# Filler identity transposes on the tensor engine around the adaLN sums, the first input units and the layer-norm transposes

A Trainium2 kernel in raw Bass, reviewed for correctness before it was run.

## The reference

~~~python
import jax, jax.numpy as jnp
from jax import lax
import numpy as np
D_MODEL = 2048
BATCH = 1
SEQ = 256
DEPTH = 2
CHUNK = 64
N_EVEN = (DEPTH + 1) // 2
N_ODD = DEPTH // 2
POOL_WIDTH = D_MODEL // 2
POOL_WINDOWS = (2, 4, 8, 16)
POOL_GROUP = POOL_WIDTH // len(POOL_WINDOWS)
GLA_HEADS = 4
GLA_DV = (D_MODEL // 2) // GLA_HEADS
GLA_DK = GLA_DV // 2
GLA_GATE_RANK = 16
GLA_TAU = 16.0
OFF_Q = POOL_WIDTH
OFF_K = OFF_Q + GLA_HEADS * GLA_DK
OFF_V = OFF_K + GLA_HEADS * GLA_DK
OFF_R = OFF_V + GLA_HEADS * GLA_DV
OFF_LR = OFF_R + GLA_HEADS * GLA_DV
P_AB = OFF_LR + GLA_GATE_RANK
MIX_AB = POOL_WIDTH + GLA_HEADS * GLA_DV
ATT_HEADS = 16
ATT_HEAD_DIM = D_MODEL // ATT_HEADS
ATT_PAST_CHUNKS = 8
REL_CLIP = 256
FFN_DIM = 5504
CONV_WIDTH = 3
ALPHA = (2.0 * DEPTH) ** 0.25
BETA = (8.0 * DEPTH) ** -0.25
LN_EPS = 1e-5
kernel_name = "hybrid_pool_gla_chunkattn_deepnorm_adaln"
def layer_norm(x, g, b):
    xf = x.astype(jnp.float32)
    mu = jnp.mean(xf, axis=-1, keepdims=True)
    var = jnp.mean(jnp.square(xf - mu), axis=-1, keepdims=True)
    return ((xf - mu) * lax.rsqrt(var + LN_EPS)).astype(x.dtype) * g + b
def multiscale_pool(u, w_pool, pool_scale):
    S_ = u.shape[1]
    uf = u.astype(jnp.float32)
    cs = jnp.cumsum(uf, axis=1)
    t = jnp.arange(1, S_ + 1, dtype=jnp.float32)
    outs = []
    for gi, w in enumerate(POOL_WINDOWS):
        sl = slice(gi * POOL_GROUP, (gi + 1) * POOL_GROUP)
        cs_g = cs[:, :, sl]
        lagged = jnp.pad(cs_g[:, :S_ - w, :], ((0, 0), (w, 0), (0, 0)))
        count = jnp.minimum(t, float(w))[None, :, None]
        d = (cs_g - lagged) / count - uf[:, :, sl]
        outs.append(jnp.einsum('bsc,cd->bsd', d.astype(u.dtype), w_pool[gi]))
    return jnp.concatenate(outs, axis=-1) * pool_scale
def gla_chunked(q, k, v, log_a):
    B_, S_, H, DK = q.shape
    DV = v.shape[-1]
    nc = S_ // CHUNK
    def blocks(t):
        return t.astype(jnp.float32).reshape(B_, nc, CHUNK, H, t.shape[-1]).transpose(1, 0, 3, 2, 4)
    qb = blocks(q) * (DK ** -0.5)
    kb, vb, gb = blocks(k), blocks(v), blocks(log_a)
    b = jnp.cumsum(gb, axis=3)
    b_last = b[:, :, :, -1:, :]
    q_dec = qb * jnp.exp(b)
    k_inv = kb * jnp.exp(-b)
    k_dec = kb * jnp.exp(b_last - b)
    causal = jnp.tril(jnp.ones((CHUNK, CHUNK), dtype=bool))
    scores = jnp.where(causal, jnp.einsum('nbhid,nbhjd->nbhij', q_dec, k_inv), 0.0)
    o_intra = jnp.einsum('nbhij,nbhjv->nbhiv', scores, vb)
    decay = jnp.exp(b_last)
    def step(state, inp):
        q_n, k_n, v_n, decay_n = inp
        o_inter = jnp.einsum('bhid,bhdv->bhiv', q_n, state)
        state = decay_n[:, :, 0, :, None] * state + jnp.einsum('bhjd,bhjv->bhdv', k_n, v_n)
        return state, o_inter
    state0 = jnp.zeros((B_, H, DK, DV), jnp.float32)
    _, o_inter = lax.scan(step, state0, (q_dec, k_dec, vb, decay))
    o = o_intra + o_inter
    return o.transpose(1, 0, 3, 2, 4).reshape(B_, S_, H, DV)
def even_mixer(u, w_in, w_gate_lr, b_gate, gla_norm_g, w_pool, pool_scale, w_out):
    B_, S_, _ = u.shape
    z = u @ w_in
    q = z[..., OFF_Q:OFF_K].reshape(B_, S_, GLA_HEADS, GLA_DK)
    k = z[..., OFF_K:OFF_V].reshape(B_, S_, GLA_HEADS, GLA_DK)
    v = z[..., OFF_V:OFF_R].reshape(B_, S_, GLA_HEADS, GLA_DV)
    r = z[..., OFF_R:OFF_LR]
    gate_pre = z[..., OFF_LR:] @ w_gate_lr + b_gate
    log_a = (jax.nn.log_sigmoid(gate_pre.astype(jnp.float32)) / GLA_TAU).reshape(B_, S_, GLA_HEADS, GLA_DK)
    o = gla_chunked(q, k, v, log_a)
    mu = jnp.mean(o, axis=-1, keepdims=True)
    var = jnp.mean(jnp.square(o - mu), axis=-1, keepdims=True)
    o = ((o - mu) * lax.rsqrt(var + LN_EPS)).reshape(B_, S_, GLA_HEADS * GLA_DV).astype(u.dtype)
    y_b = jax.nn.silu(r) * (o * gla_norm_g)
    y_a = multiscale_pool(z[..., :POOL_WIDTH], w_pool, pool_scale)
    return jnp.concatenate([y_a, y_b], axis=-1) @ w_out
def chunk_band_attention(q, k, v, rel_bias):
    B_, S_, H, dh = q.shape
    nc = S_ // CHUNK
    pad = ATT_PAST_CHUNKS * CHUNK
    band = pad + CHUNK
    kp = jnp.pad(k, ((0, 0), (pad, 0), (0, 0), (0, 0)))
    vp = jnp.pad(v, ((0, 0), (pad, 0), (0, 0), (0, 0)))
    qi = jnp.arange(CHUNK)[:, None]
    kj = jnp.arange(band)[None, :]
    rel = jnp.clip(pad + qi - kj, -REL_CLIP, REL_CLIP) + REL_CLIP
    bias = rel_bias[:, rel].astype(jnp.float32)
    scale = dh ** -0.5
    def one_chunk(n):
        start = n * CHUNK
        q_n = lax.dynamic_slice_in_dim(q, start, CHUNK, axis=1)
        k_n = lax.dynamic_slice_in_dim(kp, start, band, axis=1)
        v_n = lax.dynamic_slice_in_dim(vp, start, band, axis=1)
        s = jnp.einsum('blhd,bjhd->bhlj', q_n, k_n).astype(jnp.float32) * scale + bias
        s = jnp.where(kj >= pad - start, s, -1e30)
        p = jax.nn.softmax(s, axis=-1).astype(v.dtype)
        return jnp.einsum('bhlj,bjhd->blhd', p, v_n)
    out = lax.map(one_chunk, jnp.arange(nc))
    return out.transpose(1, 0, 2, 3, 4).reshape(B_, S_, H * dh)
def odd_mixer(u, w_qkv, rel_bias, w_o):
    B_, S_, _ = u.shape
    qkv = (u @ w_qkv).reshape(B_, S_, 3, ATT_HEADS, ATT_HEAD_DIM)
    attn = chunk_band_attention(qkv[:, :, 0], qkv[:, :, 1], qkv[:, :, 2], rel_bias)
    return attn @ w_o
def conv_ffn(u, w_up, conv_w, conv_b, w_down):
    S_ = u.shape[1]
    h = u @ w_up
    a, g = h[..., :FFN_DIM], h[..., FFN_DIM:]
    gp = jnp.pad(g, ((0, 0), (CONV_WIDTH - 1, 0), (0, 0)))
    gc = conv_b
    for i in range(CONV_WIDTH):
        gc = gc + gp[:, i:i + S_, :] * conv_w[i]
    return (jax.nn.gelu(gc) * a) @ w_down
def setup_inputs(seed: int = 0) -> dict:
    key = jax.random.key(seed)
    ks = jax.random.split(key, 20)
    D = D_MODEL
    def nrm(k, shape, scale):
        return jax.random.normal(k, shape, jnp.float32) * scale
    return {
        "x": nrm(ks[0], (BATCH, SEQ, D), 1.0),
        "c": nrm(ks[1], (BATCH, D), 1.0),
        "w_ada": nrm(ks[2], (DEPTH, D, 6 * D), 0.2 * D ** -0.5),
        "b_ada": nrm(ks[3], (DEPTH, 6 * D), 0.01),
        "ln_g": 1.0 + nrm(ks[4], (DEPTH, 2, D), 0.02),
        "ln_b": nrm(ks[5], (DEPTH, 2, D), 0.02),
        "w_in_ab": nrm(ks[6], (N_EVEN, D, P_AB), D ** -0.5),
        "w_gate_lr": nrm(ks[7], (N_EVEN, GLA_GATE_RANK, GLA_HEADS * GLA_DK), GLA_GATE_RANK ** -0.5),
        "b_gate": nrm(ks[8], (N_EVEN, GLA_HEADS * GLA_DK), 0.1),
        "gla_norm_g": 1.0 + nrm(ks[9], (N_EVEN, GLA_HEADS * GLA_DV), 0.02),
        "w_pool": nrm(ks[10], (N_EVEN, len(POOL_WINDOWS), POOL_GROUP, POOL_GROUP), POOL_GROUP ** -0.5),
        "pool_scale": 1.0 + nrm(ks[11], (N_EVEN, POOL_WIDTH), 0.02),
        "w_out_ab": nrm(ks[12], (N_EVEN, MIX_AB, D), BETA * MIX_AB ** -0.5),
        "w_qkv": nrm(ks[13], (N_ODD, D, 3 * D), D ** -0.5),
        "rel_bias": nrm(ks[14], (N_ODD, ATT_HEADS, 2 * REL_CLIP + 1), 0.5),
        "w_o": nrm(ks[15], (N_ODD, D, D), BETA * D ** -0.5),
        "w_up": nrm(ks[16], (DEPTH, D, 2 * FFN_DIM), D ** -0.5),
        "conv_w": nrm(ks[17], (DEPTH, CONV_WIDTH, FFN_DIM), CONV_WIDTH ** -0.5),
        "conv_b": nrm(ks[18], (DEPTH, FFN_DIM), 0.02),
        "w_down": nrm(ks[19], (DEPTH, FFN_DIM, D), BETA * FFN_DIM ** -0.5),
    }
def reference(x, c, w_ada, b_ada, ln_g, ln_b, w_in_ab, w_gate_lr, b_gate, gla_norm_g, w_pool,
              pool_scale, w_out_ab, w_qkv, rel_bias, w_o, w_up, conv_w, conv_b, w_down):
    cond = jax.nn.silu(c)
    for l in range(DEPTH):
        mod = (cond @ w_ada[l] + b_ada[l])[:, None, :]
        sh1, sc1, g1, sh2, sc2, g2 = jnp.split(mod, 6, axis=-1)
        u = x * (1.0 + sc1) + sh1
        if l % 2 == 0:
            e = l // 2
            y = even_mixer(u, w_in_ab[e], w_gate_lr[e], b_gate[e], gla_norm_g[e],
                           w_pool[e], pool_scale[e], w_out_ab[e])
        else:
            o = l // 2
            y = odd_mixer(u, w_qkv[o], rel_bias[o], w_o[o])
        x = layer_norm(ALPHA * x + (1.0 + g1) * y, ln_g[l, 0], ln_b[l, 0])
        u = x * (1.0 + sc2) + sh2
        y = conv_ffn(u, w_up[l], conv_w[l], conv_b[l], w_down[l])
        x = layer_norm(ALPHA * x + (1.0 + g2) * y, ln_g[l, 1], ln_b[l, 1])
    return x
_drawn_inputs = setup_inputs
def setup_inputs(seed=0):
    import zlib
    import numpy as np
    out = dict(_drawn_inputs(seed))
    spreads = {}
    factors = {'b_ada': 5.477,
     'w_gate_lr': 3.425,
     'b_gate': 8.0,
     'gla_norm_g': 8.0,
     'pool_scale': 8.0,
     'conv_b': 8.0}
    for name, (base, spread) in spreads.items():
        noise = np.random.default_rng([zlib.crc32(name.encode()), seed]).standard_normal(out[name].shape)
        drawn = base * np.exp(spread * noise) if base else spread * noise
        out[name] = __import__('jax').numpy.asarray(drawn.astype(out[name].dtype))
    for name, factor in factors.items():
        out[name] = (out[name] * factor).astype(out[name].dtype)
    return out
~~~

## The kernel before

This version passed the check below.

Parts that the change does not touch are left out, as marked.

~~~python
import concourse.bass as bass
from concourse import mybir
from contextlib import ExitStack
D = 2048
S = 256
P = 128
F = 5504
KT = D // P
NT = S // P
NCOL = 512
UNIT = 2048
CH = 64
POOL_W = D // 2
WINDOWS = (2, 4, 8, 16)
PG = POOL_W // len(WINDOWS)
GH, GDV, GDK, GRANK, GTAU = 4, 256, 128, 16, 16.0
OFF_Q = POOL_W
OFF_K = OFF_Q + GH * GDK
OFF_V = OFF_K + GH * GDK
OFF_R = OFF_V + GH * GDV
OFF_LR = OFF_R + GH * GDV
AH, AD = 16, 128
REL = 256
DEPTH = 2
ALPHA = (2.0 * DEPTH) ** 0.25
EPS = 1e-5
FT = F // P
FT_A = 20
FT_B = FT - FT_A
NEG = -1e30
RAW_SLOTS, HL_SLOTS, ADA_SLOTS, ADA_FIRST = 4, 2, 4, 8
CONST_COLS = 2 * P
BAND = 3 * P
def plan():
    four = (4, 4, 4, 4)
    phases = []
    for layer in range(DEPTH):
        if layer % 2 == 0:
            phases += [(layer, "in", 8, four), (layer, "out", 4, four)]
        else:
            phases += [(layer, "qkv", 12, four), (layer, "o", 4, four)]
        phases += [(layer, "up_a", FT_A // 2, four), (layer, "down_a", 4, (4, 4, 4, 4, 2, 2)),
                   (layer, "up_b", FT_B // 2 + 1, four), (layer, "down_b", 4, (4, 4, 4, 4, 4, 3))]
    out, unit, chunk = {}, 0, 0
    for layer, name, chunks, kts in phases:
        out[layer, name] = dict(chunks=chunks, kts=kts, n=len(kts), unit=unit, chunk=chunk)
        unit += chunks * len(kts) - (2 if name == "up_b" else 0)
        chunk += chunks
    return out
Q, K, V0, V1, R0, R1, P0, P1 = 2, 3, 4, 5, 6, 7, 0, 1
IN_ORDER = [(Q, 0), (K, 0), (V0, 0), (Q, 1), (K, 1), (V0, 1)]
IN_ORDER += [(c, g) for c in (V1, R0, R1, P0, P1) for g in (0, 1)]
IN_ORDER += [(Q, 2), (K, 2), (Q, 3), (K, 3)]
IN_ORDER += [(c, g) for c in (R0, R1, P0, P1, V0, V1) for g in (2, 3)]
PART_CHUNKS = [Q, K, V0, V1, R0, R1, P0, P1]
PART_BANKS = {c: 2 * (n % 3) for n, c in enumerate(PART_CHUNKS[:6])} | {P0: 0, P1: 2}
PART_SLOT = {IN_ORDER.index((c, 1)): n for n, c in enumerate(PART_CHUNKS)}
FULL_CHUNKS = [Q, K, R0, R1, P0, P1, V0, V1]
FULL_BANKS = {c: 2 * (n % 2) for n, c in enumerate(FULL_CHUNKS)}
FULL_SLOT = {IN_ORDER.index((c, 3)): n for n, c in enumerate(FULL_CHUNKS)}
IN_UNITS, FRONT_UNITS = 32, 48
OUT_ORDER = [(c, j) for c in (0, 1, 2) for j in (0, 1)] + [(c, j) for c in (0, 1, 2) for j in (2, 3)]
OUT_ORDER += [(3, j) for j in range(4)]
OUT_BANKS = (0, 2, 4, 0)
OUT_LAST = {IN_UNITS + OUT_ORDER.index((c, 3)): c for c in range(4)}
LR_SLOT, GATE_SLOT = 17, 19
HEAD_S1 = {21 + h: h for h in range(GH)}
HEAD_S2 = {30 + h: h for h in range(GH)}
HEAD_S3 = {31 + h: h for h in range(GH)}
POOL_MEAN = {26: (0, 1), 28: (2, 3)}
POOL_MAP = {27: (0, 1), 29: (2, 3)}
Y_B_T = {36: (4, 5), 37: (6, 7)}
UP_ORDER = [(0, 0), (1, 0), (0, 1), (1, 1), (2, 0), (2, 1)] + [(c, j) for j in (2, 3) for c in (0, 1, 2)]
UP_BANKS = (2, 0, 6)
UP_END = {UP_ORDER.index((c, 3)): c for c in range(3)}
QKV_FIRST = [(c, j) for j in range(4) for c in (0, 1)]
QKV_UNITS, ATT_UNITS = 48, 64
QKV_COLS = [4 * s + g for g in range(4) for s in range(3)]
O_ORDER = [(0, 0), (0, 1), (0, 2), (1, 0), (1, 1), (1, 2), (0, 3), (1, 3)] + [(c, j) for c in (2, 3) for j in range(4)]
O_LAST = {c: QKV_UNITS + O_ORDER.index((c, 3)) for c in range(4)}
HEAD_SLOT = [12 * (h // 4) + 8 + (h % 4) * (2 if h < 12 else 1) for h in range(AH)]
SLOT_T = {a: h for h, a in enumerate(HEAD_SLOT)}
SLOT_S = {a + 1: h for h, a in enumerate(HEAD_SLOT)}
SLOT_PT = {a + 3: h for h, a in enumerate(HEAD_SLOT)}
SLOT_PV = {a + 4: h for h, a in enumerate(HEAD_SLOT)}
ADA_PAIRS = [(0, 0, g) for g in range(4)] + [(0, 2, n) for n in range(2)] + [(0, 3, g) for g in range(4)]
ADA_PAIRS += [(0, 5, n) for n in range(2)] + [(1, 0, g) for g in range(4)] + [(1, 3, g) for g in range(2)]
ADA_PAIRS += [(1, 2, n) for n in range(2)] + [(1, 3, g) for g in (2, 3)] + [(1, 5, n) for n in range(2)]
LATE_PAIRS = (8, 9)
UP_PIECES = {0: {1: (2, 3), 5: (4, 5), 8: (6, 7)}, 1: {1: (2, 3), 2: (4, 5), 3: (6, 7)}}
AFTER_UP = {0: 8, 1: 22}
def ada_plan():
    PH = plan()
    at = {}
    def fill(m, first, counts):
        left = [(m + k, r) for k in range(sum(counts) // KT) for r in range(KT)]
        for s, n in enumerate(counts):
            at[first + s] = at.get(first + s, []) + left[:n]
            left = left[n:]
        assert not left
    fill(1, -1, [4] * 4)
    fill(2, 3, [3, 3, 3, 3, 2, 2])
    fill(3, 9, [3, 3, 3, 3, 2, 2])
    fill(4, 15, [2, 2, 3, 2, 2, 3, 2, 2, 3, 2, 2, 3, 2, 2, 2, 1, 1, 1, 1, 2, 4, 4, 3, 3, 1, 3, 1, 3, 1, 1])
    first = PH[0, "up_a"]["unit"]
    fill(8, first - 3, [2, 2, 0, 3, 3, 3, 3])
    fill(9, first + 4, [5, 5, 6])
    for m, layer in ((10, 0), (22, 1)):
        first = PH[layer, "up_a"]["unit"]
        fill(m, first + 16, [1, 2, 1] * 4)
        fill(m + 1, first + 28, [1, 2, 1] * 4)
    first = PH[0, "down_a"]["unit"] + 3
    for m in range(12, 16):
        fill(m, first + KT * (m - 12), [1] * KT)
    fill(16, first + 64, [1, 1, 1, 2, 1, 1, 1, 1, 1, 2, 1, 1, 1, 1])
    fill(17, first + 78, [1, 2, 1] * 4)
    first = PH[1, "qkv"]["unit"]
    for n, m in enumerate((18, 19, 20, 21)):
        fill(m, first + (4, 18, 32, 45)[n], [1, 2, 1] * 4)
    ends = {m: max(s for s in at if (m, KT - 1) in at[s]) for m in range(1, len(ADA_PAIRS))}
    sum_at = {m: s + 2 for m, s in ends.items()}
    sum_at |= {m: ends[m] + 1 for m in LATE_PAIRS} | {1: 2, 2: 12, 3: 16, 6: 39}
    sums, number = {}, {(0, 0): 0}
    for m in range(1, len(ADA_PAIRS)):
        for k in range(2 if ADA_PAIRS[m][1] in (2, 5) else 1):
            sums.setdefault(sum_at[m] + k, []).append((m, k))
            number[m, k] = len(number)
    assert [r for s in sorted(at) for r in at[s]] == [(m, r) for m in range(1, len(ADA_PAIRS)) for r in range(KT)]
    return at, sums, number
def build(nc, A, out):
    f32, f32r, i32 = mybir.dt.float32, mybir.dt.float32r, mybir.dt.int32
    ALU = mybir.AluOpType
    ACT = mybir.ActivationFunctionType
    AX = mybir.AxisListType
    PH = plan()
    ctx = ExitStack()
    with ctx:
        used = [2048]
        def region(size):
            at = used[0]
            used[0] += (size + 31) // 32 * 32
            return at
        def place(name, shape, at, dt=f32):
            return nc.alloc_sbuf_tensor_at(name, shape, dt, offset=at)
        raw = place("w_raw", [P, RAW_SLOTS, UNIT], region(RAW_SLOTS * UNIT * 4))
        whi = place("w_hi", [P, HL_SLOTS, UNIT], region(HL_SLOTS * UNIT * 4), f32r)
        wlo = place("w_lo", [P, HL_SLOTS, UNIT], region(HL_SLOTS * UNIT * 4), f32r)
        ada_w = place("ada_w", [P, ADA_SLOTS, 2 * NCOL], region(ADA_SLOTS * 2 * NCOL * 4))
        ada_acc = place("ada_acc", [P, 2 * NCOL], region(2 * NCOL * 4))
        r_gate = region(D * 4)
        gate = place("gate", [P, D], r_gate)
# ... lines 152 to 202 left out
        def cst(i):
            return consts[:, i * P:(i + 1) * P]
        ident, ones = cst(0), cst(1)
        sum_inc, sum_suf = sums_in[:, 0:P], sums_in[:, P:2 * P]
        C_CONV = 2 * 96
        C_POOL = C_CONV + DEPTH * 4 * FT
        C_NORM = C_POOL + 8
        C_LNG = C_NORM + 8
        C_LNB = C_LNG + 64
# ... lines 212 to 221 left out
        bank = [ctx.enter_context(nc.psum_tensor(f"bank{i}", [P, NCOL], f32)) for i in range(8)]
        T = bank[4:6]
        ada_p = bank[6]
        def att_o(h):
            return bank[7] if h < 12 else T[0]
        sems = {}
        def sem(name):
            if name not in sems:
                sems[name] = ctx.enter_context(nc.semaphore(name))
# ... lines 231 to 253 left out
        U_FIRST, U_MIX, U_LN, U_ATT = 0, 8, {0: 16, 1: 24, 2: 48}, 32
        T_MIX, T_LN = 0, {0: 8, 1: 16, 2: 24}
# ... lines 256 to 267 left out
        H_LAYER = FT_A // 2 + FT_B // 2 + 1
        Y0 = {(0, "out"): 0, (0, "down_a"): 4, (0, "down_b"): 8, (1, "o"): 12, (1, "down_a"): 16,
              (1, "down_b"): 20}
        ADA_ROWS, ADA_SUMS, SUM_NO = ada_plan()
        ATT_U = PH[1, "qkv"]["unit"]
# ... lines 273 to 276 left out
        GATE_NO = {(0, 2): 1, (0, 5): 2, (1, 2): 3, (1, 5): 4}
        ROW_SRC = 15
# ... lines 279 to 418 left out
        def _(act):
# ... lines 420 to 438 left out
            def hid_out(key):
                def tail(c):
# ... lines 441 to 445 left out
                    for t in range(NT):
                        ins = nc.scalar.activation(g_tok[:, t, 0:width], bank[b + t][:, 0:width], ACT.Copy)
                    ins.then_inc(acc_free, 1)
                return tail
            act.dma_start(rows[0:96, 0:DEPTH, :], A["b_ada"].rearrange("l (r c) -> r l c", c=P)
                          ).then_inc(sem("b_ada_in"), 16)
            act.wait_ge(sem("c_T"), 1)
            nc.scalar.activation(silu_c[:, :], bank[2][:, 0:KT], ACT.Silu).then_inc(sem("silu_c"), 1)
            def x_piece(v):
                act.wait_ge(sem("xT_full"), v + 1)
                nc.scalar.activation(xT[:, 2 * v:2 * v + 2, :], bank[7].rearrange("p (k s) -> p k s", k=2), ACT.Copy
                                     ).then_inc(sem("xT_out"), 1)
            def u_piece(v):
# ... lines 459 to 486 left out
            for s in range(FRONT_UNITS):
# ... lines 488 to 493 left out
                if s in PART_SLOT:
# ... lines 495 to 497 left out
                    for t in range(NT):
                        ins = nc.scalar.activation(z[:, t, c * NCOL:(c + 1) * NCOL], bank[PART_BANKS[c] + t][:, :],
                                                   ACT.Copy)
                    ins.then_inc(sem("z_part"), 1)
# ... lines 502 to 510 left out
                if s == LR_SLOT + 1:
                    act.wait_ge(sem("lr_one"), 1)
                    act.wait_ge(sem("lr"), 1)
                    nc.scalar.activation(lrT[0:GRANK, :], bank[7][0:GRANK, 0:S], ACT.Copy).then_inc(sem("lr_out"), 1)
                if s == GATE_SLOT:
                    act.wait_ge(sem("gate_pre"), 1)
# ... lines 517 to 552 left out
                for v in Y_B_T.get(s, ()):
                    mix_piece(v, bank[7 - v % 2], C_NORM + 2 * (v - 4))
            def ln_sd(s):
                act.wait_ge(sem("ln_var"), s + 1)
# ... lines 557 to 652 left out
            for u in range(ATT_UNITS):
# ... lines 654 to 657 left out
                if u in (6, 7) or 8 <= u < QKV_UNITS and u % 4 == 3:
# ... lines 659 to 661 left out
                    for t in range(NT):
                        ins = nc.scalar.activation(qkv[:, t, at:at + NCOL], bank[2 * (c % 2) + t][:, :], ACT.Copy)
                    ins.then_inc(acc_free, 1)
                if u in SLOT_T:
# ... lines 666 to 697 left out
        def _(dve):
# ... lines 699 to 766 left out
            def y_out(key, first, stats, banks=(0, 2, 0, 2), ends=None):
                ph = PH[key]
                def tail(c):
# ... lines 770 to 772 left out
                    for t in range(NT):
                        ins = nc.vector.tensor_tensor(y_tmp[:, t, :], bank[banks[c] + t][:, :], gate[:, cs], ALU.mult)
                    ins.then_inc(acc_free, 1)
                    dve.wait_ge(acc_free, ph["chunk"] + c + 3)
# ... lines 777 to 907 left out
            dve.wait_ge(sem("rows_T"), 1)
            nc.vector.tensor_copy(cols[:, 0:C_CONV], bank[0][:, 0:C_CONV]).then_inc(sem("cols_in"), 1)
            dve.wait_ge(sem("cols_in"), 1)
            ada_evac(0, 0)
# ... lines 912 to 930 left out
            def gla_norm(h):
                dve.wait_ge(sem("gla_o"), h + 1)
                for t in range(NT):
                    ins = nc.vector.bn_stats(gbn[:, t * GH + h, :], bank[7][:, t * GDV:(t + 1) * GDV])
                link(ins)
                for t in range(NT):
# ... lines 937 to 939 left out
                for t in range(NT):
                    ins = nc.vector.scalar_tensor_tensor(
                        z[:, t, OFF_Q + h * GDV:OFF_Q + (h + 1) * GDV], bank[7][:, t * GDV:(t + 1) * GDV],
                        gmv[:, t * GH + h, 0:1], z[:, t, OFF_R + h * GDV:OFF_R + (h + 1) * GDV],
                        ALU.subtract, ALU.mult)
# ... lines 945 to 948 left out
            for s in range(FRONT_UNITS):
# ... lines 950 to 960 left out
                if s == 5:
                    dve.wait_ge(sem("rows_T"), 2)
                    nc.vector.tensor_copy(cols[:, C_CONV:n_cols], bank[7][:, 0:n_cols - C_CONV]
                                          ).then_inc(sem("cols_in"), 1)
                if s == 12:
# ... lines 966 to 970 left out
                if s in FULL_SLOT:
# ... lines 972 to 976 left out
                    for t in range(NT):
                        ins = nc.vector.tensor_tensor(z[:, t, cs], z[:, t, cs], bank[FULL_BANKS[c] + t][:, :], ALU.add)
                    ins.then_inc(sem("z_done"), 1)
                if s - 1 in POOL_MAP:
# ... lines 981 to 1026 left out
            for u in range(ATT_UNITS):
# ... lines 1028 to 1039 left out
                if u in SLOT_PT:
                    h = SLOT_PT[u]
                    dve.wait_ge(sem("att_pT"), h + 1)
                    nc.vector.tensor_copy(probT[:, h % 2, :], bank[7][:, 0:3 * P]).then_inc(sem("att_pT_out"), 1)
                if 1 <= u < 4:
                    ln_lo(1, 2 * u)
# ... lines 1046 to 1049 left out
                if u < ATT_UNITS - 1:
                    lo_unit(ATT_U + u + 2)
                if u in SLOT_S:
                    h = SLOT_S[u]
                    dve.wait_ge(sem("att_exp"), h + 1)
                    nc.vector.reciprocal(rinv[:, h % 2, :], rsum[:, h % 2, :]).then_inc(sem("att_rinv"), 1)
                if u in SLOT_PV:
                    h = SLOT_PV[u]
                    cs = slice(h * AD, (h + 1) * AD)
                    dve.wait_ge(u_hi_done, U_ATT + h + 1)
                    nc.vector.tensor_tensor(att_hi[:, :, D + h * AD:D + (h + 1) * AD],
                                            att_o(h)[:, 0:S].rearrange("p (t s) -> p t s", t=NT),
                                            att_hi[:, :, cs].bitcast(f32), ALU.subtract).then_inc(u_ready, 1)
                if u < 4:
                    ln_affine(1, u)
                beside(ATT_U + u)
            layer_norm(2, False, unit_no((1, "up_a"), 0, 1))
            mlp(1)
            layer_norm(3, True)
        @block.gpsimd
        def _(pool):
            srcs = [A[name][l] if w is None else A[name][l, w] for l in range(DEPTH)
                    for name, w in (("conv_w", 0), ("conv_w", 1), ("conv_w", 2), ("conv_b", None))]
            for i, src in enumerate(srcs + [A["pool_scale"][0], A["gla_norm_g"][0]]):
                pool.dma_start(rows[0:src.shape[0] // P, 2 + i, :], src.rearrange("(r c) -> r c", c=P)
                               ).then_inc(sem("rows_in"), 16)
            for i, name in enumerate(("ln_g", "ln_b")):
                for l in range(DEPTH):
                    pool.dma_start(rows[32 * l:32 * l + 32, 12 + i, :], A[name][l].rearrange("w (r c) -> (w r) c", c=P)
                                   ).then_inc(sem("rows_in"), 16)
            pool.wait_ge(sem("toep_in"), 16)
            nc.gpsimd.memset(toep[0:CH, :, 0:CH], NEG).then_inc(sem("toep_mask"), 1)
        @block.tensor
        def _(pe):
            def unit(u, parts, u_of, first, last, banks, after=None, late=None):
                pe.wait_ge(w_hi, u + 1)
                if after is not None:
                    pe.wait_ge(u_ready, after)
                def h_at(kt, t):
                    return u_of[0][:, kt, t * P:(t + 1) * P] if u_of else att_hi[:, t, kt * AD:(kt + 1) * AD]
                def l_at(kt, t):
                    return u_of[1][:, kt, t * P:(t + 1) * P] if u_of else att_hi[:, t, D + kt * AD:D + (kt + 1) * AD]
                width = UNIT // (8 if len(parts) == 8 else 4)
                slot = u % HL_SLOTS
                for n, (k, kt) in enumerate(parts):
                    if late is not None and kt == late[0]:
                        pe.wait_ge(h_lo, late[1])
                    w = whi[:, slot, k * width:(k + 1) * width]
                    for t in range(NT):
                        nc.tensor.matmul(banks[t][:, 0:width], h_at(kt, t), w,
                                         start=first and n == 0, stop=False)
                        ins = nc.tensor.matmul(banks[t][:, 0:width], l_at(kt, t), w,
                                               start=False, stop=False)
                ins.then_inc(wh_used, 1)
                pe.wait_ge(w_lo, u + (RAW_SLOTS + 1))
                for n, (k, kt) in enumerate(parts):
                    w = wlo[:, slot, k * width:(k + 1) * width]
                    for t in range(NT):
                        ins = nc.tensor.matmul(banks[t][:, 0:width], h_at(kt, t), w,
                                               start=False, stop=last and n == len(parts) - 1)
                ins.then_inc(w_used, 1)
            def ada_sum(m, k):
                acc = acc_of(m)
                pe.wait_ge(a_step, m * KT + (A0 + KT))
                pe.wait_ge(a_out, SUM_NO[m, k] + 1)
                p = sum_bank(m)
                if ADA_PAIRS[m][1] in (2, 5):
                    ins = nc.tensor.matmul(ada_p[:, :], ones, acc[:, k * NCOL:(k + 1) * NCOL], start=True, stop=True)
                else:
                    for q in range(8):
                        ins = nc.tensor.matmul(p[:, q:q + 1], acc[:, q * P:(q + 1) * P], ones[:, 0:1],
                                               start=True, stop=True)
                ins.then_inc(a_sum, 1)
            def beside(s):
                for m, k in ADA_SUMS.get(s, ()):
                    ada_sum(m, k)
            def chunks(key, lo, hi, u_of=(uhi, ulo), mid=None, late=None):
                ph = PH[key]
                start = [sum(ph["kts"][:j]) for j in range(ph["n"])]
                for c in range(lo, hi):
                    small = key[1] == "up_b" and c == 11
                    n = 2 if small else ph["n"]
                    third = key[1] == "up_a" and c == 3
                    pe.wait_ge(acc_free, ph["chunk"] + (c if third else c + 1))
                    banks = bank[2 * (c % 2):2 * (c % 2) + 2]
                    for j in range(n):
                        k0, kn = (8 * j, 8) if small else (start[j], ph["kts"][j])
                        unit(unit_no(key, c, j), [(k, k0 + k) for k in range(kn)], u_of, j == 0, j == n - 1, banks,
                             None, late)
                        if third and j < 2:
                            mid(2 + j)
                        elif j == 0 and mid:
                            mid(c)
                        beside(unit_no(key, c, j))
            def hidden_T(layer, name, c, nf=2):
                q = H_LAYER * layer + H0[name] + c
                pe.wait_ge(acc_free, PH[layer, name]["chunk"] + c + 3)
                pe.wait_ge(h_mul, q + 1)
                for s in range(2):
                    for k in range(nf):
                        for t in range(NT):
                            ins = nc.tensor.transpose(T[s][:, k * S + t * P:k * S + (t + 1) * P],
                                                      g_tok[:, t, (s * nf + k) * P:(s * nf + k + 1) * P], ident)
                ins.then_inc(h_T, 1)
            def up_first(layer):
                key, s = (layer, "up_a"), 2 * layer
                ph = PH[key]
                ln_T(s, (0, 1))
                for e, (c, j) in enumerate(UP_ORDER):
                    u = ph["unit"] + e
                    if j == 0:
                        pe.wait_ge(acc_free, ph["chunk"] + min(c, 1) + 1)
                    if c == 2 and j == 0:
                        pe.wait_ge(a_out, SUM_NO[AFTER_UP[layer], 0] + 1)
                    unit(u, [(k, 4 * j + k) for k in range(4)], (uhi, ulo), j == 0, j == 3,
                         bank[UP_BANKS[c]:UP_BANKS[c] + 2], 2 + U_LN[s] + 2 * j + 2)
                    if e < 3:
                        ln_T(s, (2 * e + 2, 2 * e + 3))
                    if e == 4:
                        pe.wait_ge(t_free, 2 + T_LN[s] + 8)
                    if e == 10:
                        if not layer:
                            pe.wait_ge(a_out, SUM_NO[LATE_PAIRS[1], 0] + 2)
                        hidden_T(layer, "up_a", 0)
                    beside(u)
# ... lines 1175 to 1189 left out
            def channels_T(src, to, base, v):
                pe.wait_ge(t_free, base + v + 1)
                for k in range(2):
                    for t in range(NT):
                        ins = nc.tensor.transpose(to[:, k * S + t * P:k * S + (t + 1) * P], src(t, 2 * v + k), ident)
                ins.then_inc(t_full, 1)
            def rows_T(first, last, to):
                sizes = [96] * 2 + [FT] * 8 + [8, 8, 64, 64]
                at = 0
                for i in range(first, last):
                    ins = nc.tensor.transpose(to[:, at:at + sizes[i]], rows[0:sizes[i], i, :],
                                              ident[0:sizes[i], 0:sizes[i]])
                    at += sizes[i]
                ins.then_inc(sem("rows_T"), 1)
            def x_T(v):
# ... lines 1205 to 1207 left out
                for k in range(2):
                    for t in range(NT):
                        ins = nc.tensor.transpose(bank[7][:, k * S + t * P:k * S + (t + 1) * P],
                                                  x[:, t, (2 * v + k) * P:(2 * v + k + 1) * P], ident)
                ins.then_inc(sem("xT_full"), 1)
            pe.wait_ge(sem("const_in"), 16)
            pe.wait_ge(sem("c_in"), 16)
            nc.tensor.transpose(bank[2][:, 0:KT], rows[0:KT, ROW_SRC - 1, :], ident[0:KT, 0:KT]
                                ).then_inc(sem("c_T"), 1)
            pe.wait_ge(sem("b_ada_in"), 16)
            rows_T(0, 2, bank[0])
            x_T(0)
            x_T(1)
            ada_sum(0, 0)
            def low_rank(first, last):
                to = bank[7][0:GRANK, 0:S]
                for kt in range(first, last):
                    nc.tensor.matmul(to, w_lrh[:, kt, :], uhi[:, kt, :], start=kt == 0, stop=False)
# ... lines 1226 to 1228 left out
            def gla_T(h):
                if h:
                    pe.wait_ge(sem("qk_dec"), h)
                for t in range(NT):
# ... lines 1233 to 1236 left out
                    nc.tensor.transpose(T[0][:, S + t * P:S + (t + 1) * P],
                                        z[:, t, OFF_Q + h * GDK:OFF_Q + (h + 1) * GDK], ident)
                    ins = nc.tensor.transpose(T[1][:, ts], z[:, t, OFF_K + h * GDK:OFF_K + (h + 1) * GDK], ident)
                ins.then_inc(sem("gla_T"), 1)
            def gla_scores(h):
# ... lines 1242 to 1250 left out
                for c in range(3):
                    t, r = c // 2, slice(c % 2 * CH, (c % 2 + 1) * CH)
                    to = T[0][:, S:2 * S] if c == 1 else T[1][:, c // 2 * GDV:(c // 2 + 1) * GDV]
                    ins = nc.tensor.matmul(to, kdec[r, t, h * GDK:(h + 1) * GDK],
                                           z[r, t, OFF_V + h * GDV:OFF_V + (h + 1) * GDV], start=True, stop=True)
                ins.then_inc(sem("gla_so"), 1)
            def gla_values(h):
                pe.wait_ge(sem("gla_st"), h + 1)
                if h:
                    pe.wait_ge(sem("gla_n"), h)
                for t in range(NT):
                    to = bank[7][:, t * GDV:(t + 1) * GDV]
                    ins = nc.tensor.matmul(to, scT[:, h % 2, t, :], z[:, t, OFF_V + h * GDV:OFF_V + (h + 1) * GDV],
                                           start=True, stop=False, skip_group_check=True)
                    for c in (2 * t, 2 * t + 1):
                        if c:
                            r = slice(c % 2 * CH, (c % 2 + 1) * CH)
                            ins = nc.tensor.matmul(to[r, :], qdT[:, h, c * CH:(c + 1) * CH], state[:, h % 2, c - 1, :],
                                                   start=False, stop=True, skip_group_check=True)
                ins.then_inc(sem("gla_o"), 1)
            def pool_mean(g):
                pe.wait_ge(sem("z_done"), 5 + g // 2)
                if g < 2:
                    pe.wait_ge(sem("qk_dec"), GH)
                else:
                    pe.wait_ge(t_free, 2 + T_MIX + g - 1)
                for k in range(2):
                    col = (2 * g + k) * P
                    to = T[g % 2]
                    nc.tensor.matmul(to[:, k * S:(k + 1) * S], z[:, 0, col:col + P], band[:, g, 0:S],
                                     start=True, stop=False)
                    ins = nc.tensor.matmul(to[:, k * S + P:(k + 1) * S], z[:, 1, col:col + P], band[:, g, S:S + P],
                                           start=False, stop=True)
                ins.then_inc(sem("pool_T"), 1)
            def pool_map(g):
                pe.wait_ge(sem("pool_T_out"), g + 1)
                for d in range(2):
                    for k in range(2):
                        ins = nc.tensor.matmul(T[g % 2][:, d * S:(d + 1) * S], w_pool[:, g, k, d * P:(d + 1) * P],
                                               dT[:, g % 2, k, :], start=k == 0, stop=k == 1)
                ins.then_inc(t_full, 1)
            for u in range(FRONT_UNITS):
                if u < IN_UNITS:
                    c, j = IN_ORDER[u]
                    b = PART_BANKS[c] if j < 2 else FULL_BANKS[c]
                    first, last, after = j % 2 == 0, j % 2 == 1, 2 + U_FIRST + 2 * j + 2
                    if j == 0 and PART_CHUNKS.index(c) >= 3:
                        pe.wait_ge(sem("z_part"), PART_CHUNKS.index(c) - 2)
                    if j == 2:
                        n = FULL_CHUNKS.index(c)
                        if n < 2:
                            pe.wait_ge(sem("z_part"), 7 + n)
                        else:
                            pe.wait_ge(sem("z_done"), n - 1)
                else:
                    c, j = OUT_ORDER[u - IN_UNITS]
                    b = OUT_BANKS[c]
                    first, last, after = j == 0, j == 3, 2 + U_MIX + 2 * j + 2
                    if j == 0:
                        pe.wait_ge(*((sem("z_done"), 7 + c) if c < 2 else (sem("gla_st"), GH) if c == 2 else
                                     (acc_free, 2 + PH[0, "out"]["chunk"] + 1)))
                unit(u, [(k, 4 * j + k) for k in range(4)], (uhi, ulo), first, last, bank[b:b + 2], after)
                if u in (2, 7, 10):
                    if u == 7:
                        pe.wait_ge(sem("cols_in"), 2)
                    for v in {2: (2, 3), 7: (4, 5), 10: (6, 7)}[u]:
                        x_T(v)
                if u == 4:
                    pe.wait_ge(sem("rows_in"), 16 * 14)
                    pe.wait_ge(sem("xT_out"), 4)
                    rows_T(2, 14, bank[7])
                if u == LR_SLOT:
                    pe.wait_ge(sem("lr_lo"), 1)
                    pe.wait_ge(sem("xT_out"), 8)
                    low_rank(0, 12)
                if u == LR_SLOT + 1:
                    low_rank(12, KT).then_inc(sem("lr"), 1)
                if u == GATE_SLOT:
                    pe.wait_ge(sem("lr_out"), 1)
                    pe.wait_ge(sem("gla_in"), 32)
                    pe.wait_ge(sem("z_part"), 6)
                    for t in range(NT):
                        ins = nc.tensor.matmul(T[t][:, :], lrT[0:GRANK + 1, t * P:(t + 1) * P], w_g[:, :],
                                               start=True, stop=True)
                    ins.then_inc(sem("gate_pre"), 1)
                if u in HEAD_S1:
                    if u == 21:
                        pe.wait_ge(sem("log_a"), 1)
                        pe.wait_ge(sem("pool_in"), 16 * 6)
                        pe.wait_ge(sem("z_done"), 2)
                    gla_T(HEAD_S1[u])
                if u in HEAD_S2:
                    gla_scores(HEAD_S2[u])
                if u in HEAD_S3:
                    gla_values(HEAD_S3[u])
                for g in POOL_MEAN.get(u, ()):
                    pool_mean(g)
                for g in POOL_MAP.get(u, ()):
                    pool_map(g)
                for v in Y_B_T.get(u, ()):
                    pe.wait_ge(sem("y_b"), v - 3)
                    if v == 5:
                        pe.wait_ge(a_out, 1 + SUM_NO[5, 1] + 1)
                    channels_T(lambda t, k: z[:, t, OFF_Q + (k - 8) * P:OFF_Q + (k - 7) * P], bank[7 - v % 2], T_MIX, v)
                if u == 39:
                    pe.wait_ge(t_free, 2 + T_MIX + 8)
                beside(u)
            def ln_T(s, pieces):
                for v in pieces:
                    pe.wait_ge(sem("ln_chunk"), 4 * s + v // 2 + 1)
                    channels_T(lambda t, k: x[:, t, k * P:(k + 1) * P], T[v % 2], T_LN[s], v)
            mlp(0)
            ln_T(1, (0, 1))
            def att_scores(h):
                pe.wait_ge(sem("att_qk"), h + 1)
                pe.wait_ge(sem("att_exp"), h)
                sb, q, k = T[1], qkT[:, h % 2, 0:S], qkT[:, h % 2, S:2 * S]
                nc.tensor.matmul(sb[:, 0:P], q[:, 0:P], k[:, 0:P], start=True, stop=True)
                nc.tensor.matmul(sb[:, P:3 * P], q[:, P:S], k[:, 0:S], start=True, stop=True
                                 ).then_inc(sem("att_s"), 1)
            def att_prob_T(h):
                pe.wait_ge(sem("att_p"), h + 1)
                if h <= 12:
                    pe.wait_ge(u_ready, 2 + U_ATT + h)
                else:
                    pe.wait_ge(sem("att_pT_out"), h)
                for j in range(3):
                    ins = nc.tensor.transpose(bank[7][:, j * P:(j + 1) * P], prob[:, h % 2, j * P:(j + 1) * P], ident)
                ins.then_inc(sem("att_pT"), 1)
            def att_values(h):
                pe.wait_ge(sem("att_pT_out"), h + 1)
                pe.wait_ge(acc_free, 2 + PH[1, "qkv"]["chunk"] + 3 * (h // 4) + 3)
                if h >= 12:
                    pe.wait_ge(sem("att_qk"), AH)
                    pe.wait_ge(u_ready, 2 + U_ATT + h)
                v0 = 2 * D + h * AD
                to = att_o(h)
                nc.tensor.matmul(to[:, 0:S], qkv[:, 0, v0:v0 + AD], probT[:, h % 2, 0:S], start=True, stop=False)
                nc.tensor.matmul(to[:, P:S], qkv[:, 1, v0:v0 + AD], probT[:, h % 2, 2 * P:3 * P],
                                 start=False, stop=True).then_inc(sem("att_o"), 1)
            def att_heads_T(h):
                pe.wait_ge(acc_free, 2 + PH[1, "qkv"]["chunk"] + 3 * (h // 4) + 2)
                if h:
                    pe.wait_ge(sem("att_qk"), h)
                else:
                    pe.wait_ge(t_free, 2 + T_LN[1] + 8)
                for j in range(2):
                    for t in range(NT):
                        ins = nc.tensor.transpose(T[0][:, j * S + t * P:j * S + (t + 1) * P],
                                                  qkv[:, t, j * D + h * AD:j * D + (h + 1) * AD], ident)
                ins.then_inc(sem("att_T"), 1)
            for u in range(ATT_UNITS):
                if u < QKV_UNITS:
                    (c, j), u_of = QKV_FIRST[u] if u < 8 else (u // 4, u % 4), (uhi, ulo)
                    after = 2 + U_LN[1] + 2 * j + 2 if u < 8 else None
                else:
                    (c, j), u_of = O_ORDER[u - QKV_UNITS], None
                    after = 2 + U_ATT + 4 * j + 4
                if j == 0:
                    pe.wait_ge(acc_free, PH[1, "qkv" if u < QKV_UNITS else "o"]["chunk"] + c + 1)
                unit(ATT_U + u, [(k, 4 * j + k) for k in range(4)], u_of, j == 0, j == 3,
                     bank[2 * (c % 2):2 * (c % 2) + 2], after)
                if u < 3:
                    ln_T(1, (2 * u + 2, 2 * u + 3))
                if u in SLOT_S:
                    att_scores(SLOT_S[u])
                if u in SLOT_PT:
                    att_prob_T(SLOT_PT[u])
                if u in SLOT_PV:
                    att_values(SLOT_PV[u])
                if u in SLOT_T:
                    att_heads_T(SLOT_T[u])
                beside(ATT_U + u)
            mlp(1)
_INS = ["x", "c", "w_ada", "b_ada", "ln_g", "ln_b", "w_in_ab", "w_gate_lr", "b_gate", "gla_norm_g", "w_pool",
# ... lines 1426 to 1443 left out
def kernel(**inputs):
# ... lines 1445 to 1449 left out
    for name, a in [(n, inputs[n]) for n in _INS] + list(constant_tables().items()):
        a = np.ascontiguousarray(a)
        arrays[f"in_{name}"] = a
        args[name] = nc.dram_tensor(f"in_{name}", a.shape, mybir.dt.from_np(a.dtype), kind="ExternalInput").ap()
    out = nc.dram_tensor("out_x", (1, S, D), mybir.dt.float32, kind="ExternalOutput").ap()
# ... lines 1455 to 1458 left out
~~~

## The change

The tensor engine's clock drops when the array sits idle, so the units that follow a long wait run at half rate. The change adds `warm(n)`, which issues n identity transposes into the first 128 columns of bank 7. It is called before the waits of three adaLN sums, before unit 0, after unit 2 of the front loop, and around the first two layer-norm transposes. The results are never read; the aim is only to keep the array busy until real operands arrive.

~~~diff
--- before.py
+++ after.py
@@ -86,8 +86,11 @@
 ADA_PAIRS = [(0, 0, g) for g in range(4)] + [(0, 2, n) for n in range(2)] + [(0, 3, g) for g in range(4)]
 ADA_PAIRS += [(0, 5, n) for n in range(2)] + [(1, 0, g) for g in range(4)] + [(1, 3, g) for g in range(2)]
 ADA_PAIRS += [(1, 2, n) for n in range(2)] + [(1, 3, g) for g in (2, 3)] + [(1, 5, n) for n in range(2)]
 LATE_PAIRS = (8, 9)
+WARM_SUMS = {0: 100, 1: 64, 9: 80}
+WARM_U = {0: 26, 2: 18}
+WARM_LN, WARM_LN_U = 46, 12
 UP_PIECES = {0: {1: (2, 3), 5: (4, 5), 8: (6, 7)}, 1: {1: (2, 3), 2: (4, 5), 3: (6, 7)}}
 AFTER_UP = {0: 8, 1: 22}
 def ada_plan():
     PH = plan()
@@ -1107,10 +1110,15 @@
                     for t in range(NT):
                         ins = nc.tensor.matmul(banks[t][:, 0:width], h_at(kt, t), w,
                                                start=False, stop=last and n == len(parts) - 1)
                 ins.then_inc(w_used, 1)
+            def warm(n):
+                for _ in range(n):
+                    nc.tensor.transpose(bank[7][:, 0:P], ident, ident)
             def ada_sum(m, k):
                 acc = acc_of(m)
+                if m in WARM_SUMS:
+                    warm(WARM_SUMS[m])
                 pe.wait_ge(a_step, m * KT + (A0 + KT))
                 pe.wait_ge(a_out, SUM_NO[m, k] + 1)
                 p = sum_bank(m)
                 if ADA_PAIRS[m][1] in (2, 5):
@@ -1308,8 +1316,10 @@
                     first, last, after = j == 0, j == 3, 2 + U_MIX + 2 * j + 2
                     if j == 0:
                         pe.wait_ge(*((sem("z_done"), 7 + c) if c < 2 else (sem("gla_st"), GH) if c == 2 else
                                      (acc_free, 2 + PH[0, "out"]["chunk"] + 1)))
+                if u == 0:
+                    warm(WARM_U[0])
                 unit(u, [(k, 4 * j + k) for k in range(4)], (uhi, ulo), first, last, bank[b:b + 2], after)
                 if u in (2, 7, 10):
                     if u == 7:
                         pe.wait_ge(sem("cols_in"), 2)
@@ -1354,12 +1364,18 @@
                     channels_T(lambda t, k: z[:, t, OFF_Q + (k - 8) * P:OFF_Q + (k - 7) * P], bank[7 - v % 2], T_MIX, v)
                 if u == 39:
                     pe.wait_ge(t_free, 2 + T_MIX + 8)
                 beside(u)
+                if u == 2:
+                    warm(WARM_U[2])
             def ln_T(s, pieces):
+                if pieces == (0, 1):
+                    warm(WARM_LN)
                 for v in pieces:
                     pe.wait_ge(sem("ln_chunk"), 4 * s + v // 2 + 1)
                     channels_T(lambda t, k: x[:, t, k * P:(k + 1) * P], T[v % 2], T_LN[s], v)
+                if pieces == (0, 1):
+                    warm(WARM_LN_U)
             mlp(0)
             ln_T(1, (0, 1))
             def att_scores(h):
                 pe.wait_ge(sem("att_qk"), h + 1)
~~~

## The check

The check is the build for the chip, then a run in the instruction-level simulator with its race detector on. The run must end, and the outputs must be finite and agree with the reference within bounds. The ways it can end:

A. it passes
B. a data race: two accesses to the same memory (SBUF, PSUM or DRAM) that nothing orders, a PSUM bank conflict among them
C. a semaphore race: a wait that different increments can meet, or an increment or clear that is not ordered with a wait and can change what the wait sees
D. deadlock or hang: instructions wait on each other for ever, whether the build finds the cycle, the simulator stops, or the run times out
E. NaN or inf turns up in an output or on the way
F. wrong values: finite, but they differ from the reference by more than the check allows
G. a read of memory that was never written or still holds another tile's data, or an access out of bounds
H. the build refuses the kernel: no space, an operand or instruction that the hardware rules do not allow, or a check of the builder such as low-precision accumulation
I. the chip stops the program with an error

## The review, before the run

Only one thing is new on the machine: `nc.tensor.transpose(bank[7][:, 0:P], ident, ident)`, issued n times with no wait and no increment. So the question at each call site is who owns bank 7 then.

**Start, `ada_sum(0, 0)`, 100 transposes (least trusted).** The tensor stream reads `x_T(0)`, `x_T(1)`, `ada_sum(0, 0)`.
- `x_T` fills `bank[7][:, k * S + t * P:...]`, all 512 columns, and raises `xT_full`.
- The scalar engine waits `act.wait_ge(sem("xT_full"), v + 1)`, copies all of `bank[7]` into `xT`, then raises `xT_out`.
- `warm(100)` sits ahead of both waits in `ada_sum`, and those are on `a_step` and `a_out`, not `xT_out`.
- The hidden lines of `x_T` stand before its transposes, so they can at most order `x_T(1)` after the copy of piece 0.

Nothing orders the filler after the copy that takes `xT_out` to 2. The tensor engine goes straight from the last transpose of `x_T(1)` to writing columns 0:128, while the scalar engine is only being released to read them. This is an unordered write and read of the same bytes. It is also a two-engine access to one bank and quadrant, which the Trainium skill's page "PSUM — Partial Sum Buffer" calls a collision. The value at risk is `xT[:, 2, 0:128]`, which could become the identity. `warm(WARM_U[0])` before unit 0 has no `xT_out` wait either.

**Unit 2.** `x_T(2)` and `x_T(3)` run, then `beside(2)`. `sum_at` holds `1: 2`, so `ada_sum(1, 0)` issues 64 transposes, and `warm(18)` follows. The wait for `xT_out` of 4 comes only at `u == 4`. This is the same race with piece 3.

**`ada_sum(9, 0)`, 80 transposes.** `fill(9, first + 4, [5, 5, 6])` ends at `first + 6`, so the sum falls at `first + 7`, which is e = 7 in `up_first(0)`. `UP_BANKS[2]` is 6, so chunk 2 accumulates in banks 6 and 7. Its units are e = 4, 5, 8 and 11, so its group is open at e = 7. The filler replaces columns 0:128 of token tile 1's partial sum. If the transpose carries the start flag, the same skill page says it clears the written bits over the whole bank. The next `start=False` matmul would then overwrite columns 128:512 too. This is same-engine order, hence no race, but the values would be wrong even if the earlier races were repaired.

**`ln_T` with pieces (0, 1).**
- Layer 0: unit 39 waits `t_free` at `2 + T_MIX + 8`, so the `channels_T` uses of bank 7 are drained. Safe.
- `ln_T(1, ...)`: chunk 2 of `up_a` was evacuated before later `acc_free` waits were met. Safe.
- Layer 1: the last bank 7 use is `att_prob_T(15)`, and `att_values(15)` waits `att_pT_out` of 16. Safe.
- The trailing `warm(12)` comes before chunk 2 opens at e = 4. Safe.

**Other checks.**
- Semaphores: `warm` neither increments nor waits, so every count and threshold is unchanged and no cycle is added.
- Operands: `ident` is f32, loaded before `const_in` is waited on, and the output is 128 f32 columns within one bank. The form matches existing transposes.
- Uninitialised reads: the filler reads only `ident`.
- Non-finite values: the identity is finite, so NaN is unlikely.
- An open-group check could object at e = 7. Existing code shows `skip_group_check`, but not when that check runs. In execution the start-up race comes far earlier.

The first fault met in a run is the unordered bank 7 access between `warm(100)` and `x_piece(1)`.

Chances: A 3%, B 86%, C 1%, D 1%, E 1%, F 4%, G 1%, H 2%, I 1%.
Forecast: B.

## The result

The version failed with a data race.

~~~text
PsumBankConflict: PSUM bank conflict (core 0): Activation READ(bank7) and the earlier PE WRITE(bank7) both use PSUM bank 7, partitions 0-31, and nothing orders them: the earlier instruction is PE instruction #30 and engine Activation is only synchronized with PE instructions through #11. Two engines may not access one 2048-byte PSUM bank within the same 32-partition quadrant at the same time, reads included and whether or not their bytes overlap (here partitions 0-127 on PE and 0-127 on Activation): the bank is one single-ported RAM per partition and the hardware does not arbitrate. On trn2 the NEFF runs to completion and NRT reports TRAINIUM_NC_ERROR_TYPE_PSUM_COLLISION (NRT_EXEC_COMPLETED_WITH_ERR, code 1004), a colliding read can return corrupted data and a colliding Activation or DVE write is mostly dropped; measured for every pairing of a PE write, an Activation read or write and a DVE read or write in one block, clean across quadrants and across banks. Order the two with a semaphore wait, or put them on different banks. (neuron-cc's scheduler fences such pairs, in a pass concourse does not run; Tile serializes the accesses to each PSUM bank.)
Prior Instruction I-8358 :  PE Matmult out=[dt.float32@bank7_set:[[512, 128], [1, 128]]] in=[dt.float32@consts_58_set:[[256, 128], [1, 128]], dt.float32@consts_58_set:[[256, 128], [1, 128]]] start_tensor_calc=True stop_tensor_calc=True is_transpose=True tile_size=(128, 128) tile_position=(0, 0) 
Current Instruction I-2069 : ACT Activation wait:S[xT_full]>=2 out=[dt.float32@x_T_64_set+512:[[4096, 128], [1, 512]]] in=[dt.float32@bank7_set:[[512, 128], [1, 512]], 0, 1, 0] func=ActivationFunctionType.Copy  update:S[xT_out]++1
~~~

## The repair

A later version passed the same check. Against the failing version:

~~~diff
--- before.py
+++ after.py
@@ -1105,25 +1105,29 @@
                                                start=False, stop=False)
                 ins.then_inc(wh_used, 1)
                 pe.wait_ge(w_lo, u + (RAW_SLOTS + 1))
                 for n, (k, kt) in enumerate(parts):
                     w = wlo[:, slot, k * width:(k + 1) * width]
                     for t in range(NT):
                         ins = nc.tensor.matmul(banks[t][:, 0:width], h_at(kt, t), w,
                                                start=False, stop=last and n == len(parts) - 1)
                 ins.then_inc(w_used, 1)
-            def warm(n):
+            def warm(n, to=bank[7]):
                 for _ in range(n):
-                    nc.tensor.transpose(bank[7][:, 0:P], ident, ident)
+                    nc.tensor.transpose(to[:, 0:P], ident, ident)
             def ada_sum(m, k):
                 acc = acc_of(m)
-                if m in WARM_SUMS:
+                if m in (0, 1):
+                    pe.wait_ge(sem("xT_out"), 2 * m + 2)
                     warm(WARM_SUMS[m])
+                if m == LATE_PAIRS[1]:
+                    pe.wait_ge(a_out, SUM_NO[m, k] + 1)
+                    warm(WARM_SUMS[m], T[1])
                 pe.wait_ge(a_step, m * KT + (A0 + KT))
                 pe.wait_ge(a_out, SUM_NO[m, k] + 1)
                 p = sum_bank(m)
                 if ADA_PAIRS[m][1] in (2, 5):
                     ins = nc.tensor.matmul(ada_p[:, :], ones, acc[:, k * NCOL:(k + 1) * NCOL], start=True, stop=True)
                 else:
                     for q in range(8):
                         ins = nc.tensor.matmul(p[:, q:q + 1], acc[:, q * P:(q + 1) * P], ones[:, 0:1],
                                                start=True, stop=True)
~~~

## Why

**The fault.** `warm(n)` writes `nc.tensor.transpose(bank[7][:, 0:P], ident, ident)` with no wait of its own. `ada_sum` calls it ahead of both of its waits:

`if m in WARM_SUMS:`
`warm(WARM_SUMS[m])`

At the start the tensor stream issues one transpose for `c_T`, two in `rows_T(0, 2, bank[0])`, four in `x_T(0)` and four in `x_T(1)`. That is 1 + 2 + 4 + 4 = 11 instructions. The eleventh raises `xT_full` to 2. Next comes `ada_sum(0, 0)`, whose 100 fillers are instructions 12 to 111 in the same count.

The scalar engine's copy of piece 1 waits for `xT_full` of 2 and reads all 512 columns of bank 7. Its knowledge of the tensor engine ends at that increment, which is the message's "only synchronized with PE instructions through #11". The earlier access is #30, by this count the nineteenth filler. The printed operands agree: both inputs are the constants, and the output is 128 columns of bank 7. The copy's destination offset of 512 is column 2 * 256 of `xT`, so v = 1. The opposite order was missing as well: no shown line held the fillers until `xT_out` reached 2.

**The repair.** For pairs 0 and 1 it adds `pe.wait_ge(sem("xT_out"), 2 * m + 2)` before the filler.
- For m = 0 the threshold is 2, so both copies of the start have finished. This removes the reported conflict. `warm(WARM_U[0])` follows in tensor program order and is covered too.
- For m = 1 the threshold is 4. That sum runs in `beside(2)`, after `x_T(2)` and `x_T(3)`, so the same hazard at unit 2 is closed, as is `warm(WARM_U[2])` behind it.

These waits are a real ordering between writer and reader. They cure the race and do not merely silence the check.

The branch `if m == LATE_PAIRS[1]` and the parameter `to=bank[7]` have nothing to do with the reported message. They remove a second fault. Pair 9 is summed at e = 7 of `up_first(0)`. `UP_ORDER` gives chunk 2 the places 4, 5, 8 and 11, and its second token tile accumulates in bank 7. Eighty fillers there would have overwritten columns 0:128 of an open group. The tool prints `start_tensor_calc=True` for the filler, so by the PSUM rules the bank's written bits would have been cleared too. The repair sends these fillers to `T[1]`, which is bank 5. At e = 4 the stream has waited for `t_free` of all eight layer-norm pieces, and `hidden_T` comes only at e = 10. The added `a_out` wait fits a bank shared with an earlier sum.

**Not settled.** `sum_bank` is left out, so whether sums 8 and 9 use `T[1]` is an inference from the `a_out` wait before `hidden_T`. The failing run stopped at the start-up conflict, so the harm at unit 2 and at e = 7 was not run in that version. Why #30 is named rather than the first filler is not shown. The fillers in `ln_T` are untouched by the repair and are in the version that passed.

## On a chip

Very probably it would do harm, since the fillers follow `x_T(1)` at once and the copy is released at the same moment: the Trainium skill's page "PSUM — Partial Sum Buffer" reports that a tensor-engine write overlapping in time with a scalar-engine read of one bank and quadrant ends with status 1004 and mostly wrong data in the read. Apart from the collision, the code lets the identity replace columns 0:128 of bank 7 before the copy takes them into `xT`. Neither was measured here for this kernel.

## The review in hindsight

The review was right in letter, place and mechanism. The deciding step was to compare the filler's position with the waits of its call site: "`warm(100)` sits ahead of both waits in `ada_sum`, and those are on `a_step` and `a_out`, not `xT_out`." It then named the reader, `x_piece(1)`, and the tool reported exactly that copy.

It also found the open accumulation group at e = 7 and kept it apart from the race, as wrong values on one engine and later in the run. The repair treats the two separately in the same way. Its clearing of the `ln_T` fillers is borne out by the repaired version, which keeps them unchanged and passes. No real flaw stands out.

## What to carry to other kernels

Work whose result nobody reads still writes: for every filler instruction, find who owns its target bank at each call site and which wait proves that the last reader has finished. A signal from writer to reader does not protect the bytes against the writer's next write; that needs an order from the reader's completion to that write, such as a wait on the reader's own increment placed before the filler. Check filler on the same engine against open accumulation groups too, because for filler on the group's own row tile program order prevents the race there but not the overwritten sum.
